# A change to a kernel

A Trainium2 kernel in Tile. Each change is traced through the code before it is run; then its result is given, and at the end why.

## The inputs

From the reference program:

~~~python
D_MODEL = 1024
BATCH = 1
SEQ = 512
DEPTH = 1
CHUNK = 128
A_GROUPS = 8
A_WIDTH = 1024
A_GROUP_DIM = A_WIDTH // A_GROUPS
N_HEADS = 8
N_KV_HEADS = 2
HEAD_DIM = 128
IDX_HEADS = 8
IDX_DIM = 64
TOPK_MAX = 256
Q_BLOCK = 128
ROPE_THETA = 500000.0
ROT_DIM = HEAD_DIM // 4
IDX_ROT_DIM = IDX_DIM // 4
D_FF = -(-8 * D_MODEL // (3 * 256)) * 256
EPS = 1e-6
NEG_INF = -1e30
IN_SIZES = (A_WIDTH, A_WIDTH, N_HEADS * HEAD_DIM, N_KV_HEADS * HEAD_DIM,
            N_KV_HEADS * HEAD_DIM, IDX_HEADS * IDX_DIM, IDX_DIM, IDX_HEADS,
            D_MODEL, D_MODEL)
IN_COLS = sum(IN_SIZES)
kernel_name = "hybrid_gated_gmlp_dsa_block"
_drawn_inputs = setup_inputs
def setup_inputs(seed: int = 0) -> dict:
    key = jax.random.key(seed)
    ks = jax.random.split(key, 24)
    f32 = jnp.float32
    nrm = lambda k_, shape, scale: jax.random.normal(k_, shape, f32) * scale
    d = D_MODEL
    x = jax.random.normal(ks[0], (BATCH, SEQ, d), f32)
    c = jax.random.normal(ks[1], (BATCH, d), f32)
    offset = jax.random.randint(ks[2], (BATCH, 1), 0, 1024, dtype=jnp.int32)
    positions = offset + jnp.arange(SEQ, dtype=jnp.int32)[None, :]
    return {
        "x": x,
        "c": c,
        "positions": positions,
        "w_ada": nrm(ks[3], (DEPTH, d, 6 * d), 0.5 * d ** -0.5),
        "b_ada": nrm(ks[4], (DEPTH, 6 * d), 0.02),
        "norm1_g": 1.0 + nrm(ks[5], (DEPTH, d), 0.02),
        "w_in": nrm(ks[6], (DEPTH, d, IN_COLS), d ** -0.5),
        "gmlp_ln_g": 1.0 + nrm(ks[7], (DEPTH, A_WIDTH), 0.02),
        "gmlp_ln_b": nrm(ks[8], (DEPTH, A_WIDTH), 0.02),
        "gmlp_w_s": nrm(ks[9], (DEPTH, A_GROUPS, CHUNK, CHUNK), 0.5 * CHUNK ** -0.5),
        "gmlp_b_s": 1.0 + nrm(ks[10], (DEPTH, A_GROUPS, CHUNK), 0.02),
        "idx_k_ln_g": 1.0 + nrm(ks[11], (DEPTH, IDX_DIM), 0.02),
        "idx_k_ln_b": nrm(ks[12], (DEPTH, IDX_DIM), 0.02),
        "w_proj_a": nrm(ks[13], (DEPTH, A_WIDTH, d), A_WIDTH ** -0.5),
        "w_proj_b": nrm(ks[14], (DEPTH, N_HEADS * HEAD_DIM, d), (N_HEADS * HEAD_DIM) ** -0.5),
        "w_out": nrm(ks[15], (DEPTH, d, d), d ** -0.5),
        "norm2_g": 1.0 + nrm(ks[16], (DEPTH, d), 0.02),
        "w_ffn_in": nrm(ks[17], (DEPTH, d, 2 * D_FF), d ** -0.5),
        "w_ffn_out": nrm(ks[18], (DEPTH, D_FF, d), D_FF ** -0.5),
        "final_norm_g": 1.0 + nrm(ks[19], (d,), 0.02),
    }
def setup_inputs(seed=0):
    import zlib
    import numpy as np
    out = dict(_drawn_inputs(seed))
    spreads = {}
    factors = {'b_ada': 2.858,
     'norm1_g': 8.0,
     'gmlp_ln_g': 8.0,
     'gmlp_ln_b': 8.0,
     'gmlp_b_s': 8.0,
     'idx_k_ln_g': 8.0,
     'idx_k_ln_b': 8.0,
     'norm2_g': 8.0,
     'final_norm_g': 2.837}
    for name, (base, spread) in spreads.items():
        noise = np.random.default_rng([zlib.crc32(name.encode()), seed]).standard_normal(out[name].shape)
        drawn = base * np.exp(spread * noise) if base else spread * noise
        out[name] = __import__('jax').numpy.asarray(drawn.astype(out[name].dtype))
    for name, factor in factors.items():
        out[name] = (out[name] * factor).astype(out[name].dtype)
    return out
~~~

## The kernel

This version passes the check below. Parts that the changes do not touch are left out, as marked.

~~~python
import math
from collections import deque
from contextlib import ExitStack
import concourse.bass as bass
import concourse.tile as tile
from concourse import mybir
from concourse._compat import with_exitstack
F32 = mybir.dt.float32
F32R = mybir.dt.float32r
I32 = mybir.dt.int32
AF = mybir.ActivationFunctionType
OP = mybir.AluOpType
AX = mybir.AxisListType
S = 512
D = 1024
DFF = 2816
# ... lines 17 to 23 left out
def block_kernel(ctx: ExitStack, tc: tile.TileContext, x, positions, w_ada, b_ada, w_in,
# ... lines 25 to 27 left out
    T, V, A, P, SY = nc.tensor, nc.vector, nc.scalar, nc.gpsimd, nc.sync
    ctx.enter_context(tc.manual_schedule())
    base = ctx.enter_context(tc.tile_pool(name="base", bufs=1))
    psum = ctx.enter_context(tc.tile_pool(name="psum", bufs=1, space=bass.MemoryType.PSUM))
    x, out = x[0], out[0]
    w_ada, w_in, w_ffn_in, w_ffn_out = w_ada[0], w_in[0], w_ffn_in[0], w_ffn_out[0]
    w_pa, w_pb, w_o = w_proj_a[0], w_proj_b[0], w_out[0]
    def bank(k, name="bank"):
        return psum.tile([128, 512], F32, name=name, tag=f"b{k}", bufs=1)
    def f(ap):
        return ap.bitcast(F32)
    def rows_bcast(vec, n):
        return bass.AP(tensor=vec.tensor, offset=vec.offset, ap=[[0, 128], [1, n]])
    def mm3(o, wl, rl, start, stop, **kw):
        (wh, wlo), (rh, rlo) = wl, rl
        T.matmul(o, wh, rh, start=start, stop=False, **kw)
        T.matmul(o, wh, rlo, start=False, stop=False, **kw)
        T.matmul(o, wlo, rh, start=False, stop=stop, **kw)
    stream, wseq, chunk = [], [], {}
    st = dict(prep=0, limit=1 << 30)
    RAWB = 3
    mrot = [0]
    def add_w(src, kts, c0, n, lo=None, where=None):
        stream.append(dict(kind="w", src=src, kts=kts, c0=c0, n=n, lo=lo or V, where=where))
        wseq.append(len(stream) - 1)
        return len(stream) - 1
    def add_m(dma, fn, early=False, mid=True):
        stream.append(dict(kind="m", fn=fn, dma=dma, early=early, mid=not early and mid))
        return len(stream) - 1
    def issue(i):
        e = stream[i]
        if e["kind"] == "m" and e["early"]:
            k = mrot[0]
            mrot[0] += 1
            raw = s2pair(k % 8, F32).rearrange("p a n -> p (a n)")
        elif e["kind"] == "m" and e["mid"]:
            raw = mid.tile([128, 1024], F32, name="mraw", tag=e["mid"], bufs=1)
        else:
            raw = base.tile([128, 1024], F32, name="raw", tag="raw", bufs=RAWB)
        e["raw"] = raw
        if e["kind"] == "m":
            e["dma"](raw)
            return
        k0, nk, n = e["kts"][0], len(e["kts"]), e["n"]
        src = e["src"][k0 * 128:(k0 + nk) * 128, :]
        e["view"] = lambda t: t[:, :nk * n].rearrange("p (j n) -> p j n", j=nk)
        v = e["view"](raw)
        o = 0
        for c0, cn in (e["c0"] if isinstance(e["c0"], tuple) else ((e["c0"], n),)):
            SY.dma_start(v[:, :, o:o + cn], src[:, c0:c0 + cn].rearrange("(j p) n -> p j n", p=128))
            o += cn
# ... lines 79 to 85 left out
            hi = base.tile([128, 1024], F32R, name="hi", tag="hi", bufs=3)
            lo = base.tile([128, 1024], F32R, name="lo", tag="lo", bufs=3)
# ... lines 88 to 93 left out
            V.tensor_copy(hi[:, :m], e["raw"][:, :m])
# ... lines 95 to 99 left out
            e["lo"].tensor_sub(lo[:, :m], e["raw"][:, :m], f(hi[:, :m]))
        chunk[i] = (e["view"](hi), e["view"](lo))
    def ensure(upto):
        upto = min(upto, len(stream) - 1, st["limit"] - 1)
        while True:
            for i in range(st["prep"], min(st["prep"] + 16, len(stream), st["limit"])):
                if "raw" in stream[i]:
                    continue
                if room(i):
                    issue(i)
                elif stream[i]["kind"] == "w" or not stream[i]["mid"]:
                    break
            if st["prep"] > upto:
                break
            prep(st["prep"])
            st["prep"] += 1
# ... lines 116 to 123 left out
    def get(i, ahead=2):
        k = wseq.index(i)
        ensure(wseq[min(k + ahead, len(wseq) - 1)])
        return chunk[i]
# ... lines 128 to 137 left out
    mid = mid_stack.enter_context(tc.tile_pool(name="mid", bufs=1))
    ffn = []
    def s2pair(k, dt=F32R, name="s2"):
        return base.tile([128, 2, S], dt, name=f"{name}{k}", tag=f"S2_{k}", bufs=1)
    wa = w_ada.rearrange("(p j) n -> p j n", j=8)
    accw = mid.tile([128, 2, 2, 256], F32, name="accw", tag="P0", bufs=1)
    UNITS = tuple((k, 1) for k in range(8))
# ... lines 145 to 151 left out
    def mod_w(u):
        k0, nk = UNITS[u]
        n = 128 * nk
        nj = 4 // nk
        for j0 in range(0, 8, nj):
# ... lines 157 to 163 left out
            def fn(raw, j0=j0):
                v = raw.rearrange("p (j s n) -> p j s n", j=nj, s=2)
                for j in range(nj):
                    mac(accw[:, u % 2, :, :n], v[:, j], j0 + j, j0 + j == 0, u > 1)
            yield dma, fn
    acc = {}
    def mod_sec(sec):
        for half in range(2):
            for q in range(4):
                def dma(raw, half=half, q=q):
                    v = raw.rearrange("p (j n) -> p j n", j=2)
                    SY.dma_start(v, wa[:, 2 * q:2 * q + 2, sec * D + half * 512:sec * D + (half + 1) * 512])
                def fn(raw, half=half, q=q):
                    if q == 0:
                        acc[sec, half] = base.tile([128, 512], F32, name="acc", tag="acc", bufs=2)
                    v = raw.rearrange("p (j n) -> p j n", j=2)
                    for j in range(2):
                        mac(acc[sec, half], v[:, j], 2 * q + j, q == 0 and j == 0)
                    if q == 3:
                        ah = None
                        if sec == 5:
                            return
                        if sec == 2:
                            ah = t512("ah", F32R)
                            al = base.tile([128, 512], F32R, name="al", tag="acc", bufs=2)
                            V.tensor_copy(ah, acc[sec, half])
                            V.tensor_sub(al, acc[sec, half], f(ah))
                            acc[sec, half] = al
                        sec_done.append((sec, half, tick[0] + 2, ah))
                yield dma, fn
    def group(src, c0, n=256, K=8, mods=None, pool=False, where=None, nm=1, mraw="A2"):
        ids = []
        for k0 in range(0, K, 4):
            ids.append(add_w(src, list(range(k0, min(K, k0 + 4))), c0, n,
                             P if pool == 2 or pool and k0 % 8 == 0 else V, where.pop(0) if where else None))
            for _ in range(nm if isinstance(nm, int) else nm[k0 // 4]):
                m = next(mods, None) if mods is not None else None
                if m is not None:
                    add_m(*m, mid=mods is mm_ and mraw)
        return ids
    W1M, W1 = [], []
    mods1 = [mod_w(u) for u in range(len(UNITS))]
    for c in "00w11w22w33w44w55w66w77w":
        if c == "w":
            W1.append(add_w(w_in, [len(W1)], ((3072, 256), (2048, 512)), 768, "later"))
        else:
            W1M.append(add_m(*next(mods1[int(c)]), True))
    W_Q = [group(w_in, 3584 + 256 * g) for g in range(2)]
    W_VKI = [add_w(w_in, kts, ((3328, 256), (4096, 72)), 328) for kts in ([0, 1, 2], [3, 4, 5], [6, 7])]
    W_Q += [group(w_in, 2048 + 256 * g) for g in range(2, 4)]
    def mods_mid():
        for sec in (2, 3, 4):
            yield from mod_sec(sec)
    mm_ = mods_mid()
    W_AV = [group(w_in, 1024 + 256 * g, pool=True) for g in range(4)]
    W_AU = [group(w_in, 256 * g, pool=2) for g in range(4)]
    W_GA, W_PA = [], []
    for g in range(4):
        W_GA.append(group(w_in, 4168 + 256 * g, mods=mm_, pool=2))
        W_PA.append(group(w_pa, 256 * g, mods=mm_, pool=2))
    W_GB = [group(w_in, 5192 + 256 * g, pool=2 * (g == 1), mods=mm_ if g > 1 else None, mraw=False) for g in range(4)]
    stream[W_GB[1][0]]["lo"] = V
    W_PB = [group(w_pb, 256 * g, mods=mm_, nm=((0, 1), (1, 1), (1, 0), (0, 0))[g], mraw="k_hi") for g in range(4)]
    W_O = [add_w(w_o, [k0, k0 + 1], 512 * h, 512, V, where) for h, k0, where in
           ((0, 4, ("S2_0", "S2_1")), (0, 6, ("S2_4", "S2_5")), (1, 4, ("S2_2", "S2_3")), (1, 6, ("S2_6", "S2_7")))]
    mg = mod_sec(5)
# ... lines 230 to 237 stand in the diff
    xt = []
    for i in range(4):
        t = base.tile([128, D], F32, name=f"x{i}", tag=f"X{i}", bufs=1)
        SY.dma_start(t, x[i * 128:(i + 1) * 128, :])
        xt.append(t)
        if i == 0:
            SY.dma_start(cst[:, 0:128], consts[:, 0:128])
            issue(W1M[0])
    issue(W1M[1])
    A.activation(cs, cs, AF.Silu)
    posi = mid.tile([128, 128], I32, name="posi", tag="A0", bufs=1)
    P.dma_start(posi, positions)
# ... lines 250 to 253 left out
    P.memset(mhalf, -0.5)
    P.memset(ones, 1.0)
    V.tensor_copy(onesr, ones)
    def t512(name, dt=F32):
        return base.tile([128, 512], dt, name=name, tag="t512", bufs=3)
    def rstd(dst, src, n, scale):
        P.tensor_scalar(dst, src, scale, EPS, op0=OP.mult, op1=OP.add)
        P.tensor_tensor(dst, dst, mhalf[:, :n], op=OP.pow)
    def split(hi, lo, src):
        A.activation(hi, src, AF.Copy)
        V.tensor_sub(lo, src, f(hi))
# ... lines 265 to 267 left out
    ch = chain.append
    ch(lambda: V.tensor_copy(posf, posi))
    ch(lambda: V.tensor_scalar(ang, posf, freq, None, op0=OP.mult))
    ch(lambda: V.tensor_scalar(nl, ang, float(1.0 / (2 * math.pi)), MAGIC, op0=OP.mult, op1=OP.add))
    ch(lambda: V.tensor_scalar(nl, nl, -MAGIC, None, op0=OP.add))
    ch(lambda: V.tensor_scalar(nh, nl, MAGIC * 2048.0, None, op0=OP.add))
    ch(lambda: V.tensor_scalar(nh, nh, -MAGIC * 2048.0, None, op0=OP.add))
    ch(lambda: V.tensor_sub(nl, nl, nh))
    for pi, which in ((0, nh), (0, nl), (1, nh), (1, nl), (2, nh), (2, nl), (3, nh)):
        ch(lambda pi=pi, which=which: V.scalar_tensor_tensor(ang, which, -TWO_PI[pi], ang, op0=OP.mult, op1=OP.add))
    for cmp, sgn in ((OP.is_gt, -1.0), (OP.is_lt, 1.0)):
        ch(lambda cmp=cmp, sgn=sgn: V.tensor_scalar(t0, ang, -sgn * math.pi, sgn * 2 * math.pi, op0=cmp, op1=OP.mult))
        ch(lambda: V.tensor_add(ang, ang, t0))
    ch(lambda: V.tensor_scalar(ang, ang, 3.1415925, -3.1415925, op0=OP.min, op1=OP.max))
    ch(lambda: V.scalar_tensor_tensor(nl, ang, -1.0, ang, op0=OP.mult, op1=OP.max))
    ch(lambda: V.tensor_scalar(nl, nl, -1.0, math.pi / 2, op0=OP.mult, op1=OP.add))
    sn = mid.tile([128, 4, 128], F32, name="sn", tag="A2", bufs=1)
    tab = {"i": mid.tile([128, 2, S], F32, name="tab_i", tag="G2", bufs=1),
           "q": mid.tile([128, 2, S], F32, name="tab_q", tag="G3", bufs=1)}
    P.memset(tab["i"][:, 0], 1.0)
    P.memset(tab["i"][:, 1], 0.0)
    def sines():
        A.activation(sn[:, 0:3:2], nl[:, None, :].to_broadcast([128, 2, 128]), AF.Sin)
        A.activation(sn[:, 1], ang, AF.Sin, scale=-1.0)
        A.activation(sn[:, 3], ang, AF.Sin)
    def table_dma(kind, b):
        o = slice(b * 128, (b + 1) * 128)
        for h in range(2):
            if kind == "q":
                P.dma_start(tab["q"][h * 16:(h + 1) * 16, :, o], sn[b * 32:b * 32 + 16, 2 * h:2 * h + 2, :])
            else:
                for q in range(2):
                    P.dma_start(tab["i"][q * 64 + h * 8:q * 64 + h * 8 + 8, :, o],
# ... lines 301 to 307 left out
    for b_ in (bsc1, bsc2):
        V.tensor_scalar(b_, b_, 1.0, None, op0=OP.add)
    V.tensor_mul(bsc1, bsc1, n1c)
    Gc = base.tile([128, 2, 16], F32, name="Gc")
    gate_b = {1: base.tile([128, D], F32, name="gate1b", tag="gate", bufs=1)}
    def sec_tasks(flush=False, one=False):
        tick[0] += 1
        while sec_done:
# ... lines 316 to 318 left out
            sec, half, t, ah = sec_done[0]
# ... lines 320 to 348 left out
        return next((u for u, (k0, _) in enumerate(UNITS) if k0 == kt), None)
# ... lines 350 to 373 left out
        A.activation(hT[kt][0], pt, AF.Identity, scale=g, bias=sh)
        hf = hfs[kt] = t512("hf")
        A.activation(hf, pt, AF.Identity, scale=g, bias=sh)
# ... lines 377 to 382 left out
        A.activation(junk, xt[i], AF.Square, accum_out=ss1[:, i:i + 1])
# ... lines 384 to 412 left out
    for kt in range(8):
        hi, lo = chunk[W1[kt]]
# ... lines 415 to 418 left out
        wl = [(hi[:, 0, m * 128:(m + 1) * 128], lo[:, 0, m * 128:(m + 1) * 128]) for m in range(6)]
        hh, hl = hT[kt]
        kw = dict(skip_group_check=True)
# ... lines 422 to 448 left out
    def rope_a(key, v, kind, m, t0=0):
# ... lines 450 to 494 left out
        for tk in range(4):
            A.activation(kit[:, tk], pv[tk][:, 256:320], AF.Copy)
        for tk in range(4):
# ... lines 498 to 500 left out
        for tk in range(4):
# ... lines 502 to 504 left out
        for tk in range(4):
# ... lines 506 to 508 left out
        for tk in range(4):
# ... lines 510 to 516 left out
        for tk in range(4):
            T.transpose(kp[0][:, tk * 128:(tk + 1) * 128], kin[:, tk], ident)
    def ki_a():
        p = kp[0]
        kr.append(mid.tile([128, S], F32, name="kr", tag="A1", bufs=1))
        A.activation(kr[0], p, AF.Identity, scale=igc, bias=ibc)
# ... lines 523 to 553 left out
        P.affine_select(d, d, pattern=[[-1, 128]], compare_op=OP.is_ge, fill=fill, base=0, channel_multiplier=1)
# ... lines 555 to 567 left out
    def run_bg(us):
        while bg and us > 0:
            cost, fn = bg.popleft()
            fn()
            us -= cost
    def opt_b(ids, K, rhs, banks, evac, per_chunk=None, post=None, midway=None, step=None, ahead=2, t0=0):
        pb = [bank(b, "pb") for b in banks]
        for i in ids:
# ... lines 576 to 578 left out
            kts = stream[i]["kts"]
# ... lines 580 to 595 left out
    def opt_a_mm(o, tk, hi, lo, kts, lhs, K, first=True):
        for j, kt in enumerate(kts):
            a = tuple(t[:, tk * 128:(tk + 1) * 128] for t in lhs[kt])
            mm3(o, a, (hi[:, j], lo[:, j]), kt == 0 and first, kt == K - 1, skip_group_check=True)
# ... lines 600 to 631 left out
        for fn in QT.get(s, []):
# ... lines 633 to 692 left out
        bg.append((0.5, lambda i=i: topk_end(i)))
# ... lines 694 to 697 left out
        pb = [bank2(b, "pav") for b in nbanks()]
# ... lines 699 to 776 left out
    AS = {}
# ... lines 778 to 847 left out
    def at_T(u):
        i, hp = aun[u]
        pt, _ = AS["p", u]
        th = mid.tile([128, 4, 2, 128], F32R, name="th", tag="A2", bufs=1)
# ... lines 852 to 865 left out
    def at_pv(u):
        i, hp = aun[u]
        th, tl = AS["t", u]
# ... lines 869 to 924 left out
    for i in range(4):
        xt[i] = base.tile([128, D], F32, name=f"xr{i}", tag=f"X{i}", bufs=1)
        P.dma_start(xt[i], x[i * 128:(i + 1) * 128, :])
    mT, om, ow, oraw = {}, {}, {}, {}
    OM = {"A11": 0, "S1": 1, "S2": 2, "A12": 3, "S3": 0, "S4": 1, "A22": 2}
    OW = {"B11": ("k_lo", "A3"), "T1": ("v_hi", "v_lo"), "T2": ("G0", "G1"), "T4": ("k_lo", "A3")}
    def o_issue(*which):
        for name, kh, h, tag in (("B11", 0, 0, "A1"), ("B12", 0, 1, "A0"), ("B22", 1, 1, "A2"), ("B21", 1, 0, "k_hi")):
# ... lines 933 to 936 left out
    def o_w(key, src):
        if key in OW:
            ow[key] = tuple(mid.tile([128, 2, S], F32R, name="ow", tag=t, bufs=1) for t in OW[key])
        else:
            ow[key] = tuple(base.tile([128, 2, S], F32R, name=t, tag=t, bufs=3) for t in ("hi", "lo"))
# ... lines 942 to 944 left out
    def m_block(key):
        k, th = {"A11": (0, 0), "S2": (0, 0), "S3": (0, 0), "A21": (0, 1), "S1": (0, 1), "S4": (0, 1),
                 "A12": (2, 0), "A22": (2, 1)}[key]
        return part[0][:, k:k + 2, th * 256:(th + 1) * 256]
    def o_m(key):
        om[key] = tuple(base.tile([128, 2, 256], F32R, name="om", tag=f"S1_{OM[key] + 8 * e}", bufs=1) for e in range(2))
# ... lines 951 to 953 left out
            V.tensor_add(m_block("S1"), m_block("A21"), m_block("A22"))
# ... lines 955 to 980 left out
        for fn in O_STEPS.pop(0):
# ... lines 982 to 992 left out
    def resid(p, c0, n, slot, tk, gate):
        cs_ = slice(c0, c0 + n)
        t = t512("rt")
        V.tensor_mul(t[:, :n], p, gate[:, cs_])
        V.tensor_add(xt[tk][:, cs_], xt[tk][:, cs_], t[:, :n])
        A.activation(t[:, :n], xt[tk][:, cs_], AF.Square, scale=1.0 / 32, accum_out=ss2[:, tk, slot:slot + 1])
    def row_rstd(tk):
        V.tensor_reduce(r2[:, tk:tk + 1], ss2[:, tk], op=OP.add, axis=AX.X)
        P.tensor_tensor(r2[:, tk:tk + 1], r2[:, tk:tk + 1], mhalf[:, :1], op=OP.pow)
    HB = {}
# ... lines 1003 to 1006 left out
        for tk in (2 * half, 2 * half + 1):
# ... lines 1008 to 1012 left out
    def norm2_T(half):
        for kh in range(2):
            HB[kh, half] = [base.tile([128, 4, 256], F32R, name="h2", tag=f"S2_{(kh * 2 + half) * 2 + e}", bufs=1)
# ... lines 1016 to 1019 left out
            else:
                h2f["t", kh, 1] = [base.tile([128, 2, 256], F32, name="h2f", tag=f"S1_{kh * 2 + q}", bufs=1)
# ... lines 1022 to 1039 left out
    NQ = 18
    sraw, sw = {}, {}
    def s_issue(q):
        if q >= NQ:
            return
        c0 = (2 + q // 2) * 256 + (DFF if q % 2 else 0)
        sraw[q] = []
        both = ffn[0].tile([128, 2, 4, 2, 128], F32, name="raw", tag="E2", bufs=1) if q == -2 else None
        for kh in range(2):
# ... lines 1049 to 1051 left out
                t = ffn[0].tile([128, 4, 2, 128], F32, name="raw", tag="F0" if q > 0 else "E5", bufs=1)
            else:
                t = base.tile([128, 4, 2, 128], F32, name="raw", tag="raw", bufs=RAWB)
# ... lines 1055 to 1057 left out
    def s_pair(q, n):
        if q % 2 == 0:
            return (base.tile([128, 4, 2, 128], F32R, name="hi", tag="hi", bufs=3),
                    base.tile([128, 4, 2, 128], F32R, name="lo", tag="lo", bufs=3))
# ... lines 1062 to 1064 left out
        return tuple(base.tile([128, 4, 2, 128], F32R, name="sx", tag=f"S2_{2 + e}", bufs=1) for e in range(2))
    def s_prep(q):
# ... lines 1067 to 1070 left out
        A11, A21, A12, A22 = ra[:, :, 0], ra[:, :, 1], rb[:, :, 0], rb[:, :, 1]
        def a0():
            d["A"] = tuple(base.tile([128, 4, 128], F32R, name="sa", tag="acc", bufs=2) if q == -2 else
                           base.tile([128, 4, 128], F32R, name="sa", tag=f"S1_{4 + 2 * (q % 2) + e}", bufs=1)
                           for e in range(2))
# ... lines 1076 to 1079 left out
            V.tensor_sub(d["A"][1], A11, f(d["A"][0]))
# ... lines 1081 to 1097 left out
            V.tensor_sub(d["D"][1], rb, f(d["D"][0]))
        return [(a0, d0a, d0b), (a1, d1a, d1b), (a2, d2), (a3, d3)]
    def seed(Z, ZB, dst, src):
        Z[dst] = [bank(ZB[dst][e], "po") for e in range(2)]
        for e in range(2):
            A.activation(Z[dst][e], Z[src][e], AF.Copy)
    def keep(Z, src, tag):
        Z["s", src] = [t512("ps") if tag is None else base.tile([128, 512], F32, name="ps", tag=tag, bufs=2)
# ... lines 1106 to 1112 left out
    def oprod(k, ka, kw, start):
        if start:
            O[k] = [bank(OB[k][e], "po") for e in range(2)]
        (ah, al), (wh, wl) = om[ka], ow[kw]
        for e in range(2):
            o = slice(e * 128, (e + 1) * 128)
            for j in range(2):
                mm3(O[k][e], (ah[:, j, o], al[:, j, o]), (wh[:, j], wl[:, j]), start and j == 0, j == 1,
                    skip_group_check=True)
# ... lines 1122 to 1144 left out
    ffn.append(ctx.enter_context(tc.tile_pool(name="ffn", bufs=1)))
# ... lines 1146 to 1149 left out
    for half in range(2):
        for h in range(2):
# ... lines 1152 to 1186 left out
            else:
# ... lines 1188 to 1194 left out
                row_rstd(2)
                row_rstd(3)
# ... lines 1197 to 1200 left out
    gate_b[2] = base.tile([128, D], F32, name="gate2b", tag="gate", bufs=1)
    P.dma_start(gate_b[2], rows_bcast(b_ada[0, 5 * D:6 * D], D))
    gq, gz = {}, []
    def gtile(m):
        if m not in gq:
            if m < 12:
                gq[m] = base.tile([128, S], F32, name="gq", tag=f"S1_{m + 8 if m < 8 else m - 8}", bufs=1)
            else:
                n = 4 if m < 20 else 2
                t = ffn[0].tile([128, n, S], F32, name="gq", tag=("E5", "E6", "F1")[(m - 12) // 4], bufs=1)
                for e in range(n):
                    gq[m + e] = t[:, e]
                gz.append(t)
        return gq[m]
    fs = {}
    def f_evac(g):
        def ev(pb):
            for m in range(2):
                fs[m] = t512("fs")
                A.activation(fs[m], pb[m], AF.Silu)
        return ev
    def fu_evac(g):
        def ev(pb):
            for m in range(2):
                V.tensor_mul(gtile(2 * g + m), fs[m], pb[m])
# ... lines 1226 to 1228 left out
    def t_diff(q, *ns):
        b11, b21, b12, b22 = (h2f["t", kh, th][q] for th in range(2) for kh in range(2))
        for n in ns:
            V.tensor_sub(*((b11, b12, b11), (b12, b22, b12), (b22, b22, b11), (b21, b21, b22))[n])
    def t_split(n):
        kh, th = ((0, 0), (1, 1), (0, 1), (1, 0))[n - 1]
        t = ffn[0].tile([128, 2, 4, 256], F32R, name="tb", tag=("E2", "E4", "E3", "E7")[n - 1], bufs=1)
        for q in range(2):
            split(t[:, 0, 2 * q:2 * q + 2], t[:, 1, 2 * q:2 * q + 2], h2f["t", kh, th][q])
        TB[n] = (t[:, 0], t[:, 1])
    mgl = list(mg)
    mgr = []
    def last_mod(k):
        if k % 2 == 0:
            t = ffn[0].tile([128, 2, 1024], F32, name="mraw", tag="E6", bufs=1)
            mgr[:] = [t[:, 0], t[:, 1]]
            for e in range(2):
                mgl[k + e][0](mgr[e])
        mgl[k][1](mgr[k % 2])
    def last_gate():
        t = ffn[0].tile([128, 4, S], F32R, name="ahl", tag="E6", bufs=1)
        for half in range(2):
            ah, al = t[:, 2 * half], t[:, 2 * half + 1]
            split(ah, al, acc[5, half])
# ... lines 1253 to 1272 stand in the diff
            m = KC[len(gT)]
# ... lines 1274 to 1346 stand in the diff
        for w in range(2):
            for ci, i in enumerate(W_F[w]):
                hi, lo = chunk[i]
                for j, kt in enumerate(stream[i]["kts"]):
                    for m in range(2):
                        cc = slice(m * 128, (m + 1) * 128)
                        mm3(pf[w][m][:, o], (hi[:, j, cc], lo[:, j, cc]), tuple(t[:, j] for t in HB[ci, half]),
                            kt + half == 0, kt == 7, skip_group_check=True)
                if half == 0 and w == 1 and ci == 0:
                    low = norm2_T(1)
                    for fn in low[:3]:
                        fn()
# ... lines 1359 to 1371 left out
                    t_split(4)
    def sprod(o, wb, hb, start):
        (wh, wl), (bh, bl) = wb, hb
        for j in range(4):
            mm3(o, (wh[:, j], wl[:, j]), (bh[:, j], bl[:, j]), start and j == 0, j == 3, skip_group_check=True)
    left = []
    for q in range(-2, NQ):
        g, u = 2 + q // 2, q % 2
        d = sw[q]
        s_issue(q + 2)
        pre = s_prep(q + 1)
        half_of = lambda t, e: tuple(v[:, :, e] for v in t)
# ... lines 1384 to 1391 stand in the diff
        else:
            fs[0], fs[1] = t512("fs"), t512("fs")
            dst = fs
        cur = dict(fs)
        def out_direct(m, p, u=u, dst=dict(enumerate([dst[0], dst[1]])), cur=cur):
            if u:
                V.tensor_mul(dst[m][:, t0], cur[m][:, t0], p)
            else:
                A.activation(dst[m][:, t0], p, AF.Silu)
        def out_late(m, u=u, dst=dict(enumerate([dst[0], dst[1]])), cur=cur):
            if u:
                V.tensor_mul(dst[m][:, t1], dst[m][:, t1], cur[m][:, t1])
            else:
                A.activation(dst[m][:, t1], dst[m][:, t1], AF.Silu)
        pre[0][0]()
        sprod(R[0], d["A"], HB[0, 0], True)
        A.activation(R[1], R[0], AF.Copy)
        for fn in pre[0][1:]:
            fn()
# ... lines 1411 to 1422 stand in the diff
        sprod(R[0], A12, HB[1, 0], False)
        if not u:
            out_direct(0, R[0])
        sprod(R[2], S3_, TB[3], False)
        A.activation(ps[1], R[2], AF.Copy)
        pre[3][0]()
        pre[3][1]()
        if u:
            out_direct(0, R[0])
        V.tensor_add(dst[1][:, t1], R[3], ps[1])
        sprod(R[1], S4_, HB[1, 1], False)
        out_late(1)
        V.tensor_add(dst[0][:, t1], R[1], ps[0])
        sprod(R[2], A22, TB[4], False)
        out_late(0)
        left.append(lambda fn=out_direct, p=R[2]: fn(1, p))
        if 1 <= q <= 8:
            last_mod(q - 1)
        if q == 9:
            last_gate()
        if q == 10:
# ... lines 1444 to 1452 stand in the diff
            for k in range(2):
# ... lines 1454 to 1598 stand in the diff
def _constants():
    import numpy as np
    return np.concatenate([np.eye(128), np.triu(np.ones((128, 128)))], axis=1).astype(np.float32)
def _freqs():
    import numpy as np
    k = np.zeros((4, 32), np.float32)
    k[:, :16] = (500000.0 ** (-np.arange(0, 32, 2) / 32)).astype(np.float32)
    return k.reshape(128, 1)
def kernel(**inputs):
    import numpy as _np
    import concourse.bacc as _bacc
    import concourse.tile as _tile
# ... lines 1611 to 1623 left out
    for name in _INS:
        a = _np.ascontiguousarray(given[name])
        arrays[f"in_{name}_dram"] = a
        args.append(nc.dram_tensor(f"in_{name}_dram", a.shape, _mybir.dt.from_np(a.dtype), kind="ExternalInput").ap())
    for i, (shape, dtype) in enumerate(_OUTS):
        dt = _mybir.dt.from_np(_np.dtype(dtype))
        args.append(nc.dram_tensor(f"out_{i}_dram", shape, dt, kind="ExternalOutput").ap())
# ... lines 1631 to 1633 left out
    got = tuple(r.results[0][f"out_{i}_dram"] for i in range(len(_OUTS)))
    return got[0]
~~~

## The check

Each version is built for the chip and then run in the instruction-level simulator with its race detector on. The run must end, and the outputs must be finite and agree with the reference within bounds. A version can fail by a data race, a semaphore race, a deadlock, NaN or inf, wrong values, a read of memory that it has not written, or a refusal by the build. The simulator fills memory that was never written with NaN and refuses most reads of bytes that still belong to an earlier tile. Tile gives a tile its slot at its first write; tiles of one tag take their slots in the order in which the code first writes them, while other ready work may be reordered; a deadlock over slots is found when the kernel is built. The race detector takes semaphore waits and drains, with what follows from them, as order. Queue order serves between TensorE's matmuls and transposes, except in the row-tile case below; on another engine it does not order a compute instruction's write after an earlier compute instruction's read, whatever the distance. It also counts as data races, when nothing orders them, two engines on one PSUM bank and 32-partition quadrant, reads included; two matmuls from different row tiles of one tiling mode into one bank and quadrant; and two Pool instructions in which different Q7 cores both read or both write the same 16 partitions, the cores being counted from each operand's start partition. A wait on an engine's compute instruction covers its earlier compute instructions. Most reads of SBUF or PSUM bytes last written under another tensor's name are refused, padding included.

## Change 1, to the kernel above

~~~diff
--- before.py
+++ after.py
@@ -230,8 +230,44 @@
     wh = ["E5", "E6", "E0", "E1"]
     W_F = [group(w_ffn_in, c, where=wh) for c in (0, DFF)]
     st["limit"] = len(stream)
-    KZ, KC = (list(range(12, 16)), list(range(16, 20))), list(range(12)) + [20, 21]
-    W_FO = [[add_w(w_ffn_out, KC[k:k + 2], 512 * h, 512) for k in range(0, len(KC), 2)] for h in range(2)]
+    KZ, KC = (list(range(4, 8)) + list(range(12, 16)), list(range(8, 12)) + list(range(16, 20))), [0, 1, 2, 3, 20, 21]
+    dram = ctx.enter_context(tc.tile_pool(name="dram", bufs=1, space=bass.MemoryType.DRAM))
+    wsum = {n: dram.tile([1024, 512], F32, name=f"wsum{n}") for n in (1, 2, 3, 4)}
+    W_Z = {}
+    def add_z(key):
+        W_Z[key] = []
+        for c in range(4):
+            if key in wsum:
+                src, k0, c0 = wsum[key], 2 * c, 0
+            else:
+                src, k0, c0 = w_ffn_out, KZ[key[0]][2 * c], key[1] * 512
+            W_Z[key].append(add_w(src, [k0, k0 + 1], c0, 512))
+    def add_fo(h):
+        return [add_w(w_ffn_out, KC[k:k + 2], 512 * h, 512) for k in range(0, len(KC), 2)]
+    for key in ((0, 0), 1, 2, (1, 0), 3, 4):
+        add_z(key)
+    W_FO = [add_fo(0)]
+    add_z((1, 1))
+    W_FO.append(add_fo(1))
+    def wsum_steps():
+        def step(c, *moves):
+            o = slice(256 * c, 256 * c + 256)
+            def fn():
+                for n, add, src in moves:
+                    if isinstance(src, tuple):
+                        k = KZ[src[0]][2 * c] * 128
+                        src = w_ffn_out[k:k + 256, 512 * src[1]:512 * src[1] + 512]
+                    else:
+                        src = wsum[src][o]
+                    if add:
+                        P.dma_start(wsum[n][o], src, accum_op=OP.add)
+                    else:
+                        P.dma_start(wsum[n][o], src)
+            return fn
+        return [step(c, *m) for c in range(4) for m in (
+            ((1, 0, (0, 0)), (3, 0, (0, 1))), ((1, 1, (0, 1)), (3, 1, (1, 1))), ((2, 0, 1),), ((2, 1, (1, 1)),),
+            ((4, 0, 2),), ((4, 1, (1, 0)),))]
+    wsteps = wsum_steps()
     assert next(mm_, None) is None
     sec_done = []
     tick = [0]
@@ -1253,20 +1289,14 @@
             acc[5, half] = al
             sec_done.append((5, half, 0, ah))
     gT = {}
-    GHOME = ["E1", None, "E3", None, "E0", None, ("S1_4", "S1_5"), ("S1_6", "S1_7"), "S2_2", "S2_3", "E7", None,
-             "S2_4", "S2_5"]
+    GHOME = ["E3", None, "E7", None, "E0", None]
     spare = []
     def g_home(n):
         h = GHOME[n]
         if h is None:
             return spare.pop()
-        if isinstance(h, tuple):
-            return [base.tile([128, S], F32R, name="gs", tag=t, bufs=1) for t in h]
-        if h[0] == "S":
-            t = base.tile([128, 2, S], F32R, name="gs", tag=h, bufs=1)
-        else:
-            t = ffn[0].tile([128, 4, S], F32R, name="gs", tag=h, bufs=1)
-            spare.append((t[:, 2], t[:, 3]))
+        t = ffn[0].tile([128, 4, S], F32R, name="gs", tag=h, bufs=1)
+        spare.append((t[:, 2], t[:, 3]))
         return t[:, 0], t[:, 1]
     def g_split(upto):
         while len(gT) < min(upto, len(KC)):
@@ -1274,73 +1304,46 @@
             hi, lo = g_home(len(gT))
             split(hi, lo, gq[m])
             gT[m] = (hi, lo)
-    zr, zw, za = {}, {}, {}
-    ZW = {"T1": ("E2", "E4"), "T2": ("E1", "E3"), "T3": ("E0", "E7"), "T4": ("E2", "E4"), "B22": ("E1", "E3")}
-    ZA = {"A11": 0, "S1": 4, "S2": 6, "A12": 0, "S3": 4, "S4": 6, "A22": 0}
-    def z_issue(name):
-        kh, h = {"B11": (0, 0), "B12": (0, 1), "B21": (1, 0), "B22": (1, 1)}[name]
-        for c in range(2):
-            if name == "B11" or name == "B12" and c == 0:
-                t = base.tile([128, 2, S], F32, name="raw", tag="raw", bufs=RAWB)
-                ts = [t]
-            elif name == "B12":
-                ts = [ffn[0].tile([128, 2, S], F32, name="zraw", tag="F0", bufs=1)]
-            elif name == "B22":
-                ts = [base.tile([128, 2, S], F32, name="zraw", tag=f"S2_{2 + c}", bufs=1)]
-            else:
-                ts = [base.tile([128, 1, S], F32, name="zraw", tag=f"S1_{4 + 2 * c + e}", bufs=1) for e in range(2)]
-            k = KZ[kh][2 * c]
-            for t in ts:
-                n = t.shape[1]
-                SY.dma_start(t, w_ffn_out[k * 128:(k + n) * 128, h * 512:h * 512 + 512].rearrange("(j p) n -> p j n", p=128))
-                k += n
-            zr[name, c] = ts
-    def z_parts(ts, *others):
-        o = 0
-        for t in ts:
-            n = t.shape[1]
-            yield (t,) + tuple(x_[:, o:o + n] for x_ in others)
-            o += n
-    def w_hi(key, c, src):
-        if key in ZW:
-            t = ffn[0].tile([128, 2, 2, S], F32R, name="zw", tag=ZW[key][c], bufs=1)
-            zw[key, c] = (t[:, 0], t[:, 1])
+    za = {}
+    ZA = {"A11": (("S2_0", "S2_1"), "E2"), "S1": ("E4", ("S2_4", "S2_5")), "S2": ("E3", ("S2_6", "S2_7")),
+          "A12": ("E7", "E0"), "S3": ("E1", ("S2_2", "S2_3")), "A22": ("E2", ("S2_0", "S2_1")),
+          "S4": ("E4", ("S2_4", "S2_5"))}
+    AT_ = {"A11": (0, 0), "A21": (0, 1), "A12": (1, 0), "A22": (1, 1), "S1": (0, 1), "S4": (0, 1), "S2": (0, 0),
+           "S3": (0, 0)}
+    def a_parts(name, c):
+        kh, th = AT_[name]
+        o = slice(th * 256, (th + 1) * 256)
+        if c:
+            return [gz[kh][:, :, o]]
+        return [gq[4 + 4 * kh + e][:, o] for e in range(4)]
+    def z_sub(t, c):
+        return [t] if c else [t[:, e] for e in range(4)]
+    def a_hi(key, c):
+        h = ZA[key][c]
+        if isinstance(h, tuple):
+            t = tuple(base.tile([128, 4, 256], F32R, name="za", tag=n, bufs=1) for n in h)
         else:
-            zw[key, c] = tuple(base.tile([128, 2, S], F32R, name=n, tag=n, bufs=3) for n in ("hi", "lo"))
-        for t, hi in z_parts(zr[src, c], zw[key, c][0]):
-            A.activation(hi, t, AF.Copy)
-    def w_lo(key, c, src):
-        for t, hi, lo in z_parts(zr[src, c], *zw[key, c]):
-            V.tensor_sub(lo, t, f(hi))
-    def w_sub(o, a, b, c):
-        (o_,), (b_,) = zr[o, c], zr[b, c]
-        for a_, ob, bb in z_parts(zr[a, c], o_, b_):
-            V.tensor_sub(ob, a_, bb)
-    def a_block(name):
-        kh, th = {"A11": (0, 0), "A21": (0, 1), "A12": (1, 0), "A22": (1, 1)}[name]
-        return gz[kh][:, :, th * 256:(th + 1) * 256]
-    AT_ = {"A11": "A11", "A12": "A12", "A22": "A22", "S1": "A21", "S4": "A21", "S2": "A11", "S3": "A11"}
-    def a_hi(key):
-        za[key] = tuple(base.tile([128, 4, 256], F32R, name="za", tag=f"S2_{ZA[key] + e}", bufs=1) for e in range(2))
-        A.activation(za[key][0], a_block(AT_[key]), AF.Copy)
-    def a_lo(key):
-        V.tensor_sub(za[key][1], a_block(AT_[key]), f(za[key][0]))
-    def a_sum(key):
-        a = {n: a_block(AT_[n]) for n in AT_}
-        if key == "S1":
-            V.tensor_add(a["S1"], a_block("A21"), a["A22"])
-        elif key == "S2":
-            V.tensor_sub(a["S2"], a["S1"], a["A11"])
-        elif key == "S4":
-            V.tensor_sub(a["S4"], a["A12"], a["S2"])
-        else:
-            V.tensor_sub(a["S3"], a["A22"], a["S2"])
+            t = ffn[0].tile([128, 2, 4, 256], F32R, name="za", tag=h, bufs=1)
+            t = (t[:, 0], t[:, 1])
+        za[key, c] = t
+        for a, o in zip(a_parts(key, c), z_sub(t[0], c)):
+            A.activation(o, a, AF.Copy)
+    def a_lo(key, c):
+        hi, lo = za[key, c]
+        for a, h, l in zip(a_parts(key, c), z_sub(hi, c), z_sub(lo, c)):
+            V.tensor_sub(l, a, f(h))
+    def a_sum(key, c):
+        x_, y_ = {"S1": ("A21", "A22"), "S2": ("A11", "S1"), "S3": ("S2", "A22"), "S4": ("A12", "S2")}[key]
+        for o, a, b in zip(*(a_parts(n, c) for n in (key, x_, y_))):
+            V.tensor_sub(o, a, b)
     def z_first():
-        return [(lambda: w_hi("B11", 0, "B11"), lambda: w_lo("B11", 0, "B11")),
-                (lambda: (a_hi("A11"), w_hi("B11", 1, "B11")), lambda: (a_lo("A11"), w_lo("B11", 1, "B11"))),
-                (lambda: None, lambda: (w_sub("B11", "B12", "B11", 0), a_sum("S2"))),
-                (lambda: (w_hi("T1", 0, "B11"), a_hi("S1")),
-                 lambda: (w_sub("B11", "B12", "B11", 1), w_lo("T1", 0, "B11"), a_lo("S1")))]
+        def b(k):
+            return lambda: ensure(wseq[wseq.index(W_Z[0, 0][0]) + k])
+        st["limit"] = 1 << 30
+        return [(b(0), lambda: a_hi("A11", 0), lambda: a_lo("A11", 0)),
+                (b(1), lambda: a_hi("A11", 1), lambda: a_lo("A11", 1)),
+                (lambda: None, lambda: a_sum("S2", 0)),
+                (b(2), lambda: a_sum("S2", 1))]
     pf = [[bank(b, "pf") for b in bs] for bs in ((0, 1), (2, 3))]
     for half in range(2):
         o = slice(half * 256, (half + 1) * 256)
@@ -1384,8 +1387,9 @@
         S2_, S1_, A12, A22, S4_, S3_ = (half_of(d[k], e) for k in "CBD" for e in range(2))
         R = [bank(k, "R")[:, :256] for k in ((4, 1, 0, 7), (5, 2, 3, 6))[q % 2]]
         ps = [ffn[0].tile([128, 256], F32, name="ps", tag="rt", bufs=2) for _ in range(2)]
-        if q >= NQ - 2:
-            z_issue(("B11", "B12")[q - NQ + 2])
+        if q == NQ - 2:
+            for i in W_Z[0, 0][:2]:
+                issue(i)
         t0, t1 = slice(0, 256), slice(256, 512)
         if u:
             dst = [gtile(2 * g + m) for m in range(2)]
@@ -1411,12 +1415,14 @@
         while left:
             left.pop(0)()
         if q == NQ - 1:
-            z_issue("B21")
+            issue(W_Z[0, 0][2])
         sprod(R[3], S1_, TB[1], True)
         A.activation(ps[0], R[3], AF.Copy)
         for fn in pre[1]:
             fn()
         sprod(R[1], S2_, TB[2], False)
+        if wsteps:
+            wsteps.pop(0)()
         A.activation(R[2], R[1], AF.Copy)
         pre[2][0]()
         pre[2][1]()
@@ -1444,9 +1450,13 @@
             for b_ in (3, 2):
                 mbank[0] = b_
                 sec_tasks(one=True)
+        if wsteps:
+            wsteps.pop(0)()
+        if q == 9:
+            a_sum("S1", 0)
         if q == NQ - 2:
-            a_sum("S1")
-    z_issue("B22")
+            a_sum("S1", 1)
+    assert not wsteps
     xo = []
     def scale_g(c0, n, tk):
         if not xo:
@@ -1454,145 +1464,106 @@
                 t = ffn[0].tile([128, 2, D], F32, name="xo", tag=f"E{5 + k}", bufs=1)
                 xo.extend((t[:, 0], t[:, 1]))
         cs_ = slice(c0, c0 + n)
-        V.tensor_mul(xo[tk][:, cs_], xt[tk][:, cs_], fng[:, cs_])
+        V.tensor_mul(xo[tk][:, cs_], xt[tk][:, cs_], fng[0][:, cs_])
     def finish(tk):
         A.activation(xo[tk][:, 640:], xo[tk][:, 640:], AF.Copy, scale=r2[:, tk:tk + 1])
         V.tensor_scalar(xo[tk][:, :640], xo[tk][:, :640], r2[:, tk:tk + 1], None, op0=OP.mult)
         for c, q in ((slice(0, 640), SY), (slice(640, 1024), A)):
             q.dma_start(out[tk * 128:(tk + 1) * 128, c], xo[tk][:, c])
     Z, ZB = {}, ((4, 7), (0, 1), (2, 3), (5, 6))
-    def zprod(k, ka, kw, start):
+    def zprod(k, ka, kw, start, tasks):
         if start:
             Z[k] = [bank(ZB[k][e], "pfo") for e in range(2)]
-        (ah, al) = za[ka]
-        for c in range(2):
-            wh, wl = zw[kw, c]
+        for c, i in enumerate(W_Z[kw]):
+            wh, wl = get(i)
+            for fn in tasks[c]:
+                fn()
+            ah, al = za[ka, c // 2]
             for e in range(2):
                 o = slice(e * 128, (e + 1) * 128)
                 for j in range(2):
-                    mm3(Z[k][e], (ah[:, 2 * c + j, o], al[:, 2 * c + j, o]), (wh[:, j], wl[:, j]),
-                        start and c + j == 0, c + j == 2, skip_group_check=True)
-    def z_copy(dst, src):
+                    k_ = 2 * (c % 2) + j
+                    mm3(Z[k][e], (ah[:, k_, o], al[:, k_, o]), (wh[:, j], wl[:, j]),
+                        start and c + j == 0, c + j == 4, skip_group_check=True)
+    def z_copy(dst, src, scale=1.0):
         Z[dst] = [bank(ZB[dst][e], "pfo") for e in range(2)]
         for e in range(2):
-            A.activation(Z[dst][e], Z[src][e], AF.Copy)
+            A.activation(Z[dst][e], Z[src][e], AF.Copy, scale=scale)
     def z_out(src):
         Z["s", src] = [t512("ps") if src == 3 else base.tile([128, 512], F32, name="ps", tag="acc", bufs=2)
                        for _ in range(2)]
         for e in range(2):
             A.activation(Z["s", src][e], Z[src][e], AF.Copy)
-    def z_add(dst, src):
+    def z_add(dst, src, op):
         for e in range(2):
-            V.tensor_add(Z[dst][e], Z[dst][e], Z["s", src][e])
-    zprod(0, "A11", "B11", True)
-    w_hi("T1", 1, "B11")
-    a_hi("S2")
-    w_lo("T1", 1, "B11")
-    while left:
-        left.pop(0)()
-    w_sub("B11", "B22", "B11", 0)
-    a_lo("S2")
-    z_copy(1, 0)
-    zprod(3, "S1", "T1", True)
-    w_sub("B11", "B22", "B11", 1)
-    for c in range(2):
-        w_hi("T2", c, "B11")
-        w_lo("T2", c, "B11")
-    a_hi("A12")
-    w_hi("B21", 0, "B21")
-    a_sum("S4")
-    a_lo("A12")
-    a_sum("S3")
+            op(Z[dst][e], Z[dst][e], Z["s", src][e])
+    def hi_(key, c):
+        return lambda: a_hi(key, c)
+    def lo_(key, c):
+        return lambda: a_lo(key, c)
+    def sm_(key, c):
+        return lambda: a_sum(key, c)
+    def outs_left():
+        while left:
+            left.pop(0)()
+    fng = []
+    def load_fng():
+        fng.append(ffn[0].tile([128, D], F32, name="fng", tag="F0", bufs=1))
+        P.dma_start(fng[0], rows_bcast(final_norm_g, D))
+    zprod(0, "A11", (0, 0), True, [[outs_left, hi_("S1", 0)], [lo_("S1", 0), hi_("S1", 1)], [lo_("S1", 1), hi_("S2", 0)],
+                                   [lo_("S2", 0), hi_("S2", 1)]])
+    z_copy(1, 0, -1.0)
+    zprod(3, "S1", 1, True, [[lo_("S2", 1)], [sm_("S4", 0), hi_("A12", 0)], [sm_("S4", 1), hi_("A12", 1)],
+                             [lo_("A12", 0)]])
     z_out(3)
-    zprod(1, "S2", "T2", False)
-    w_hi("B21", 1, "B21")
-    a_hi("S3")
-    for c in range(2):
-        w_lo("B21", c, "B21")
-    for c in range(2):
-        w_sub("B12", "B22", "B12", c)
-    for c in range(2):
-        w_hi("T3", c, "B12")
-    a_lo("S3")
-    z_copy(2, 1)
-    zprod(0, "A12", "B21", False)
-    for c in range(2):
-        w_lo("T3", c, "B12")
-    a_hi("S4")
-    for c in range(2):
-        w_hi("B22", c, "B22")
-    a_lo("S4")
-    for c in range(2):
-        w_lo("B22", c, "B22")
-    zprod(2, "S3", "T3", False)
-    for c in range(2):
-        w_sub("B11", "B21", "B11", c)
-    a_hi("A22")
-    for c in range(2):
-        w_hi("T4", c, "B11")
-    a_lo("A22")
-    for c in range(2):
-        w_lo("T4", c, "B11")
+    zprod(1, "S2", 2, False, [[lo_("A12", 1)], [sm_("S3", 0)], [sm_("S3", 1), hi_("S3", 0)], [load_fng]])
+    z_copy(2, 1, -1.0)
+    zprod(0, "A12", (1, 0), False, [[lo_("S3", 0), hi_("S3", 1)], [lo_("S3", 1)], [hi_("A22", 0)],
+                                    [lo_("A22", 0), hi_("A22", 1)]])
+    zprod(2, "S3", 3, False, [[lo_("A22", 1)], [], [hi_("S4", 0)], [lo_("S4", 0), hi_("S4", 1)]])
     z_out(2)
-    zprod(1, "S4", "B22", False)
-    fng = ffn[0].tile([128, D], F32, name="fng", tag="F0", bufs=1)
-    P.dma_start(fng, rows_bcast(final_norm_g, D))
-    st["limit"] = 1 << 30
-    ensure(W_FO[0][0])
-    zprod(2, "A22", "T4", False)
-    g_split(2)
-    for h in range(2):
-        pb = [Z[h][0], Z[h][1], Z[2 + h][0], Z[2 + h][1]]
-        ids = W_FO[h]
-        if h:
-            pb.append(last)
-        for n_, i in enumerate(ids[:-3] if h else ids):
-            kts = stream[i]["kts"]
-            if h == 0:
-                g_split(2 * n_ + 2)
-            hi, lo = get(i)
-            if h == 0:
-                g_split(2 * n_ + 4)
-                if n_ in (0, 1):
-                    z_add(*((1, 3), (3, 2))[n_])
-            for tk in range(4):
-                if h and tk == 3:
-                    for z in range(2):
-                        c = slice(256 * z, 256 * z + 256)
-                        opt_a_mm(pb[3 + z][:, :256], tk, hi[:, :, c], lo[:, :, c], kts, gT, 22, False)
-                else:
-                    opt_a_mm(pb[tk], tk, hi, lo, kts, gT, 22, False)
-        if h == 0:
-            for tk in range(4):
-                resid(pb[tk], 0, 512, 0, tk, gate_b[2])
-                if tk == 1:
-                    last = bank(7, "pfo")
-                    A.activation(last[:, :256], Z[3][1][:, 256:], AF.Copy)
-                scale_g(0, 512, tk)
-            continue
-        ch = [get(i, 2 - k) for k, i in enumerate(ids[-3:])]
+    zprod(2, "A22", 4, False, [[lo_("S4", 1)], [lambda: z_add(3, 2, V.tensor_sub)], [lambda: g_split(2)],
+                               [lambda: g_split(4)]])
+    for n_, i in enumerate(W_FO[0]):
+        hi, lo = get(i)
+        g_split(2 * n_ + 6)
         for tk in range(4):
-            for z in range(2) if tk == 3 else (None,):
-                c = slice(0, 512) if z is None else slice(256 * z, 256 * z + 256)
-                o = pb[tk] if z is None else pb[3 + z][:, :256]
-                for i, (hi, lo) in zip(ids[-3:], ch):
-                    opt_a_mm(o, tk, hi[:, :, c], lo[:, :, c], stream[i]["kts"], gT, 22, False)
-                n = c.stop - c.start
-                if z is None:
-                    resid(o, 512, 512, 1, tk, gate_b[2])
-                    scale_g(512, 512, tk)
-                    row_rstd(tk)
-                    if tk < 2:
-                        finish(tk)
-                elif z == 0:
-                    resid(o, 512, n, 1, tk, gate_b[2])
-                    finish(2)
-                else:
-                    resid(o, 768, n, 2, tk, gate_b[2])
-                    scale_g(512, n, tk)
-                    row_rstd(tk)
-                    scale_g(768, n, tk)
+            opt_a_mm(Z[0][tk] if tk < 2 else Z[2][tk - 2], tk, hi, lo, stream[i]["kts"], gT, 22, False)
+    pb = [Z[0][0], Z[0][1], Z[2][0], Z[2][1]]
+    def res0(tk):
+        def fn():
+            resid(pb[tk], 0, 512, 0, tk, gate_b[2])
+            scale_g(0, 512, tk)
+        return fn
+    zprod(1, "S4", (1, 1), False, [[res0(tk)] for tk in range(4)])
+    z_add(1, 3, V.tensor_add)
+    last = bank(7, "pfo")
+    A.activation(last[:, :256], Z[3][1][:, 256:], AF.Copy)
+    pb = [Z[1][0], Z[1][1], Z[3][0], Z[3][1], last]
+    ids = W_FO[1]
+    ch = [get(i, 2 - k) for k, i in enumerate(ids)]
+    for tk in range(4):
+        for z in range(2) if tk == 3 else (None,):
+            c = slice(0, 512) if z is None else slice(256 * z, 256 * z + 256)
+            o = pb[tk] if z is None else pb[3 + z][:, :256]
+            for i, (hi, lo) in zip(ids, ch):
+                opt_a_mm(o, tk, hi[:, :, c], lo[:, :, c], stream[i]["kts"], gT, 22, False)
+            n = c.stop - c.start
+            if z is None:
+                resid(o, 512, 512, 1, tk, gate_b[2])
+                scale_g(512, 512, tk)
+                row_rstd(tk)
+                if tk < 2:
                     finish(tk)
+            elif z == 0:
+                resid(o, 512, n, 1, tk, gate_b[2])
+                finish(2)
+            else:
+                resid(o, 768, n, 2, tk, gate_b[2])
+                scale_g(512, n, tk)
+                row_rstd(tk)
+                scale_g(768, n, tk)
+                finish(tk)
 _INS = ["x", "positions", "w_ada", "b_ada", "w_in", "gmlp_ln_g", "gmlp_ln_b", "gmlp_w_s", "gmlp_b_s",
         "w_proj_a", "w_proj_b", "w_out", "w_ffn_in", "w_ffn_out", "final_norm_g", "small", "consts"]
 _OUTS = [((1, 512, 1024), "float32")]
~~~

### Trace

**Step 1, the hunks.**
- H1: `KZ` becomes 8+8 k-tiles and `KC` becomes `[0,1,2,3,20,21]`. Four DRAM tiles `wsum` [1024,512] are added, with stream entries `W_Z` and `W_FO`, and 24 Pool DMA steps.
- H2: `GHOME` is cut to E3, E7, E0 with spares.
- H3: the `z_*`/`w_*` helpers go. `a_hi`, `a_lo`, `a_sum` become per-half, on tags S2_0..7, E0..E4, E7. `z_first` calls `ensure` and lifts the limit.
- H4, H5: `issue` of `W_Z[0,0]` entries 0, 1, 2 at q=16 and q=17, on `raw`.
- H5, H6: two `wsteps` pops per q. `a_sum("S1",0)` at q=9, `a_sum("S1",1)` at q=16.
- H7: the tail. `zprod` takes streamed weights and tasks, `z_copy` takes a scale, `fng` becomes a list, and the residual of half 0 moves inside a product.

**Step 2, weight sums.** For each c the steps are: w1=B11, w3=B12; w1+=B12, w3+=B22; w2=w1; w2+=B22; w4=w2; w4+=B21. Hence w1=B11+B12, w3=B12+B22, w2=B11+B12+B22, w4=all four. c=0 covers rows 0:256 from `KZ[kh][0]`; c=3 covers 768:1024 from `KZ[kh][6]` (14 or 18). `add_z` reads `2*c` tiles, the same rows.

**Step 3, algebra.** `a_sum`: S1=A21-A22, S2=A11-S1, S4=A12-S2, S3=S2-A22.
- Z0=A11·B11+A12·B21=C11.
- Z1 starts as -A11·B11, adds S2·w2, S4·B22 and the saved S1·w1. Expanded, the A21 and A22 terms cancel, leaving A11·B12+A12·B22=C12.
- Z2 = A11·B11 - S2·w2 + S3·w3 = A21·B11 - A22·(B11+B12+B22), then +A22·w4 gives C21.
- Z3 = S1·w1 minus the Z2 saved before w4 = A21·B12+A22·B22=C22.

`z_copy(2,1,-1.0)` comes after w2 joined Z1 and before S4, and `z_out(2)` comes before "A22". Signs hold.

**Step 4, k mapping.** Half c=0 is `gq[4+4*kh+e]`, tiles 4..7 or 8..11. Half c=1 is `gz[kh]`, tiles 12..15 or 16..19. `zprod` uses `za[ka, c // 2]` and `k_ = 2*(c%2)+j`: c=0 gives 0,1; c=3 gives 2,3. The stop flag falls at c=3, j=1. The direct part covers 0..3, 20, 21, so all 22 tiles appear once.

**Step 5, are DRAM bytes ordered?** The Trainium skill's DMA page says that same-queue DMAs are unordered and that an accumulate must wait for the earlier DMA's semaphore. `wsum` are pool tiles, and the accesses go through tile slices, so RAW, WAW and WAR are tracked and given waits. The add is issued by `P`, the engine that page requires for accumulate. Within a step the two destinations differ. There are 40 pops for 24 steps, used up by q=9, and `assert not wsteps` holds. The stream limit is lifted only in `z_first`, so no `wsum` read is traced before its writes. Names `wsum1..4` carry no tag, but each has its own name, as the untagged `Gc` has. This is a small residual doubt.

**Step 6, in-place sums against late outputs.** At q=9, S1 half 0 uses columns 256:512 of tiles 4..11; tiles 10,11 finish at q=7 through `out_late`. At q=16, half 1 needs 12..19, finished at q=15. The deferred `left` entry touches columns 0:256 only. At q=17, `pre[0]` and `pre[1]` split A11 before `pre[2][1]` and `pre[3][1]` overwrite it with S2. S4 is written after `lo_("S1",1)`, and S3 after both S4 sums and after `lo_("S2",1)`. No value is lost.

**Step 7, slots for `za`.** A11 half 0 takes S2_0/1 (HB[0,0]). `pre[0][0]` is only `ensure`; the split is in `pre[0][1:]`, after `sprod(R[0], d["A"], HB[0, 0], True)`. A11 half 1 takes E2, after TB[1]'s last product. S1 takes E4 (TB[2]) and S2_4/5; S2 takes E3 and S2_6/7; A12 takes E7, E0; S3 takes E1 and S2_2/3, all after q=17. A22 reuses E2 and S2_0/1 in `zprod(0,"A12")`, past A11's product. S4 reuses E4 and S2_4/5 past S1's. `gs` takes E3 after S2, then E7 and E0 after A12. `xo` takes E5/E6 after `lo_("S4",1)`. Each wait points backwards. E tiles remain 8 KiB and S2 tiles 4 KiB.

**Step 8, are splits ready?** S1 lo half 1 is at trip 2 of the first product. S2 lo half 1 is at trip 0 of "S1". A12 lo half 1 is at trip 0 of "S2". S3 lo half 1 is at trip 1 of "A12". A22 lo half 1 is at trip 0 of "S3". S4 lo half 1 is at trip 0 of "A22". All precede their readers. `load_fng` precedes `scale_g`.

**Step 9, stream order.** Entries stand as (0,0),1,2,(1,0),3,4,FO0,(1,1),FO1, and gets run likewise. Look-ahead 2 keeps three `hi`/`lo` pairs against bufs=3. The last `get(i, 2 - k)` also holds three. Could `b(0)` already issue entry 2, so that `issue(W_Z[0, 0][2])` issues it twice? `room` is left out; even then the second raw replaces the first and holds the same bytes, and the first's only accessor is its DMA.

**Step 10, t512.** `z_out(3)` holds two of three slots until `z_add(1, 3, V.tensor_add)`, while four `res0` tasks each take an `rt`. Strict rotation would place rt1 on a held slot and lock VectorE. Allocation, however, is from the free slots: rt0 ends with its Square activation, so rt1..rt3 reuse that slot in turn. It is slow, but the cycle does not form. `acc` holds only `z_out(2)`'s two.

**Step 11, PSUM.** Z1 and Z2 are seeded by ScalarE in banks 0..3. By the Trainium skill's PSUM page, a seed is added to only where bits are set. Those banks had `pf` in both halves, and in the q loop only banks 4, 7, 5, 6 take a starting product, so the bits stay set. Bank 7 for `last` had all 512 columns written by Z0, and Z0[1] is read out by `res0(1)` first. `z_add` has one PSUM input. `Copy` with scale -1.0 is `func(scale * in)`. Closure `pb` is rebound only after `res0` ran.

**Step 12, forecast.** No fault is established. The riskiest accesses are the accumulating DRAM DMAs, closed by tracking on `P.dma_start(wsum[n][o], src, accum_op=OP.add)`, and the t512 reuse of step 10, closed by release after `resid`'s activation. A slot deadlock is the leading alternative. The version is expected to pass.

Verdict before the run: it passes the check (chance of passing: 78 in 100).

### Result

The version passed the check. It also gave the right result on a Trainium2 chip.

## Why change 1 passed

A near version produced NaN or inf:

~~~text
NonfiniteError: wsum1_72 has 131072 nan elements, 100%
~~~

From that version to this one:

~~~diff
--- before.py
+++ after.py
@@ -251,20 +251,22 @@
     W_FO.append(add_fo(1))
     def wsum_steps():
-        for c in range(4):
+        def step(c, *moves):
             o = slice(256 * c, 256 * c + 256)
-            def blk(kh, h, c=c):
-                k = KZ[kh][2 * c] * 128
-                return w_ffn_out[k:k + 256, 512 * h:512 * h + 512]
-            def put(n, src, o=o):
-                P.dma_start(wsum[n][o], src)
-            def add(n, src, o=o):
-                P.dma_start(wsum[n][o], src, accum_op=OP.add)
-            yield lambda: (put(1, blk(0, 0)), put(3, blk(0, 1)))
-            yield lambda: (add(1, blk(0, 1)), add(3, blk(1, 1)))
-            yield lambda: put(2, wsum[1][o])
-            yield lambda: add(2, blk(1, 1))
-            yield lambda: put(4, wsum[2][o])
-            yield lambda: add(4, blk(1, 0))
-    wsteps = list(wsum_steps())
+            def fn():
+                for n, add, src in moves:
+                    if isinstance(src, tuple):
+                        k = KZ[src[0]][2 * c] * 128
+                        src = w_ffn_out[k:k + 256, 512 * src[1]:512 * src[1] + 512]
+                    else:
+                        src = wsum[src][o]
+                    if add:
+                        P.dma_start(wsum[n][o], src, accum_op=OP.add)
+                    else:
+                        P.dma_start(wsum[n][o], src)
+            return fn
+        return [step(c, *m) for c in range(4) for m in (
+            ((1, 0, (0, 0)), (3, 0, (0, 1))), ((1, 1, (0, 1)), (3, 1, (1, 1))), ((2, 0, 1),), ((2, 1, (1, 1)),),
+            ((4, 0, 2),), ((4, 1, (1, 0)),))]
+    wsteps = wsum_steps()
     assert next(mm_, None) is None
     sec_done = []
~~~

The easiest place to break is Python name binding in `wsum_steps`. All 24 steps are built before any is popped, so each must keep its own `c`. In this version `step(c, *moves)` is called once per step, and each `fn` closes over its own `o = slice(256 * c, 256 * c + 256)`, `c` and `moves`. Rows 0:256, 256:512, 512:768 and 768:1024 of every `wsum` tile are therefore written.

The near version held its steps in a generator, with `yield lambda: (put(1, blk(0, 0)), ...)`. The defaults `c=c` and `o=o` froze values inside `blk`, `put` and `add`, but the yielded lambdas looked up those three names, and `o` in `wsum[1][o]`, only when called. `list(wsum_steps())` ran the generator to its end first. All lambdas then used the helpers of c=3, so only rows 768:1024 were written.

The message counts 131072 nan elements, which is 256 x 512: one whole chunk of `wsum1`. The read is likely the weight load of rows 0:256 for key 1; the message names no instruction. The rule is Python's late binding, seen in the code, plus the NaN fill of unwritten memory stated for the check.

The trace in hindsight. The forecast was right. Step 2 decided coverage by giving each c its own rows, but it assumed the binding and never tested it, and that is where the near version broke. Step 5 counted 40 pops for 24 steps; the count holds, yet the near version meets it too, so `assert not wsteps` does not protect the rows. Step 11 says too much: its claim that only banks 4, 7, 5 and 6 take a starting product in the q loop passes over `sec_tasks(one=True)` on banks 3 and 2 at q=10, whose body is not printed, so the set bits there were not shown from the code. Step 9 rested on the unprinted `room`, and step 10 on how free slots are chosen. The pass settles both for this build, along with step 5's doubt about the untagged `wsum` tiles. The chip run gave the right result, which supports steps 3 and 11 on signs and on seeding banks 0 to 3.

To carry over. Where a change builds deferred steps in a loop and runs them later, check for each name in the closure, helper functions included, whether it is bound per step or looked up at the call, then list the rows written for the first and last c.
